# A change to a kernel

A Trainium2 kernel in raw Bass. Each change is traced through the code before it is run; then its result is given, and at the end why.

## The inputs

From the reference program:

~~~python
D_MODEL = 1024
BATCH = 1
SEQ = 256
DEPTH = 2
HEAD_DIM = 64
FOX_HEADS = 8
SB_HEADS = 8
DIFF_HEADS = 4
DIFF_VDIM = 2 * HEAD_DIM
FOX_WIDTH = FOX_HEADS * HEAD_DIM
SB_WIDTH = SB_HEADS * HEAD_DIM
DIFF_QK_WIDTH = DIFF_HEADS * 2 * HEAD_DIM
DIFF_V_WIDTH = DIFF_HEADS * DIFF_VDIM
BRANCH_WIDTH = 512
N_BRANCHES = 3
Q_BLOCK = 128
FFN_DIM = 3584
N_EXPERTS = 8
TOP_K = 2
RMS_EPS = 1e-6
ALIBI_MAX_BIAS = 8.0
N_DENSE = (DEPTH + 1) // 2
N_MOE = DEPTH // 2
SPLIT_SIZES = (FOX_WIDTH, FOX_WIDTH, FOX_WIDTH, FOX_HEADS,
               SB_WIDTH, SB_WIDTH, SB_WIDTH,
               DIFF_QK_WIDTH, DIFF_QK_WIDTH, DIFF_V_WIDTH,
               N_BRANCHES * D_MODEL)
IN_DIM = sum(SPLIT_SIZES)
kernel_name = 'hybrid_fox_stickbreak_diffattn_moe_block'
_drawn_inputs = setup_inputs
def setup_inputs(seed: int = 0) -> dict:
    key = jax.random.key(seed)
    ks = jax.random.split(key, 20)
    f32 = jnp.float32
    def nrm(k, shape, s):
        return jax.random.normal(k, shape, f32) * s
    return {
        'x': nrm(ks[0], (BATCH, SEQ, D_MODEL), 1.0),
        'c': nrm(ks[1], (BATCH, D_MODEL), 1.0),
        'w_ada': nrm(ks[2], (DEPTH, 2, D_MODEL, 3 * D_MODEL), D_MODEL ** -0.5),
        'b_ada': nrm(ks[3], (DEPTH, 2, 3 * D_MODEL), 0.01),
        'norm_g': 1.0 + nrm(ks[4], (DEPTH, 4, D_MODEL), 0.02),
        'w_in': nrm(ks[5], (DEPTH, D_MODEL, IN_DIM), D_MODEL ** -0.5),
        'fox_f_bias': 2.0 + nrm(ks[6], (DEPTH, FOX_HEADS), 0.5),
        'diff_lambda': nrm(ks[7], (DEPTH, 4, HEAD_DIM), 0.1),
        'diff_subln_g': 1.0 + nrm(ks[8], (DEPTH, DIFF_VDIM), 0.02),
        'w_branch': nrm(ks[9], (DEPTH, N_BRANCHES, BRANCH_WIDTH, D_MODEL), BRANCH_WIDTH ** -0.5),
        'w_out': nrm(ks[10], (DEPTH, D_MODEL, D_MODEL), D_MODEL ** -0.5),
        'ffn_w_gate': nrm(ks[11], (N_DENSE, D_MODEL, FFN_DIM), D_MODEL ** -0.5),
        'ffn_w_up': nrm(ks[12], (N_DENSE, D_MODEL, FFN_DIM), D_MODEL ** -0.5),
        'ffn_w_down': nrm(ks[13], (N_DENSE, FFN_DIM, D_MODEL), FFN_DIM ** -0.5),
        'moe_router': nrm(ks[14], (N_MOE, D_MODEL, N_EXPERTS), D_MODEL ** -0.5),
        'moe_w_gate': nrm(ks[15], (N_MOE, N_EXPERTS, D_MODEL, FFN_DIM), D_MODEL ** -0.5),
        'moe_w_up': nrm(ks[16], (N_MOE, N_EXPERTS, D_MODEL, FFN_DIM), D_MODEL ** -0.5),
        'moe_w_down': nrm(ks[17], (N_MOE, N_EXPERTS, FFN_DIM, D_MODEL), FFN_DIM ** -0.5),
    }
def setup_inputs(seed=0):
    import zlib
    import numpy as np
    out = dict(_drawn_inputs(seed))
    spreads = {}
    factors = {}
    for name, (base, spread) in spreads.items():
        noise = np.random.default_rng([zlib.crc32(name.encode()), seed]).standard_normal(out[name].shape)
        drawn = base * np.exp(spread * noise) if base else spread * noise
        out[name] = __import__('jax').numpy.asarray(drawn.astype(out[name].dtype))
    for name, factor in factors.items():
        out[name] = (out[name] * factor).astype(out[name].dtype)
    return out
~~~

## The kernel

This version passes the check below. Parts that the changes do not touch are left out, as marked.

~~~python
import math
from contextlib import ExitStack
import concourse.bass as bass
from concourse import mybir
F32 = mybir.dt.float32
F32R = mybir.dt.float32r
I32 = mybir.dt.int32
ACT = mybir.ActivationFunctionType
ALU = mybir.AluOpType
AX = mybir.AxisListType
P = 128
D = 1024
SEQ = 256
TILES = SEQ // P
KC = D // P
HEAD = 64
NE = 8
FFN = 3584
NB = 512
UC = 2
FB = FFN // NB
HALF = D // NB
FOX, SB, DIFF = range(3)
EPS = 1e-6
MASKED = -float(2 ** 100)
FAR = -1e38
RAW = 6
SPLIT = 4
AHEAD = SPLIT - 1
ADA = 2
MIX_UNITS = 80
STEP_UNITS = 12
PASS_UNITS = STEP_UNITS * FB
MAX_OVER = 3
COLS = 1 + NE + MAX_OVER + 1
W_OFF = {}
_at = 0
for _name, _w in (("q0", 512), ("k0", 512), ("v0", 512), ("ff", 8), ("q1", 512), ("k1", 512),
                  ("v1", 512), ("q2", 512), ("k2", 512), ("v2", 512), ("gl", 3 * D)):
    W_OFF[_name] = _at
    _at += _w
# ... lines 42 to 49 stand in the diff
    UNITS += [(_j, c, c == 0, c + UC == _k) for c in range(0, _k, UC)]
for _lo in (0, 4):
    for _c in range(HALF):
        UNITS += [(len(JOBS) - 2 + _c, c, c == 0, c + UC == KC) for c in (_lo, _lo + UC)]
assert len(UNITS) == MIX_UNITS
JOB_END = {u[0]: i for i, u in enumerate(UNITS)}
HEADS = [(FOX, h) for h in range(8)] + [(SB, h) for h in range(8)] + [(DIFF, h) for h in range(4)]
SCORE_AT = [13, 14, 16, 17, 19, 20, 22, 23] + [26, 27, 29, 30, 32, 33, 35, 36] + [39, 42, 45, 48]
def mixer_events():
    ev = [(0, "ff"), (1, "logf"), (2, "lam"), (3, "cum"), (4, "cumT"), (4, "lam2")]
    for n in range(3):
        e = 12 * n
        ev += [(e + 3, "evac", 3 * n), (e + 7, "evac", 3 * n + 1), (e + 11, "evac", 3 * n + 2)]
        ev += [(e + 5, "qkT", n, 0, 0), (e + 6, "qkT", n, 0, 1), (e + 9, "qkT", n, 1, 0), (e + 10, "qkT", n, 1, 1)]
    for k, at in enumerate(SCORE_AT):
        late = HEADS[k][0] == DIFF
# ... lines 66 to 78 stand in the diff
T_AT = {key: i for i, key in enumerate(T_USES)}
NT = len(T_USES)
NH = len(HEADS)
ADA_MIX = {0: [(0, 2), (1, 0), (1, 1), (1, 2)], 1: [(2, 2), (3, 0), (3, 1), (3, 2)]}
MIX_PIECES = 4 * KC
FFN_PIECES = 2 * KC
PIECE_AT = [2 + 2 * i for i in range(MIX_PIECES)]
PIECE_LEAD = AHEAD + 2
def region(s, part):
    return part if part < 2 else 2 + s % 2
def build(nc, x, c, w_ada, b_ada, norm_g, w_in, fox_f_bias, diff_lambda, diff_subln_g, w_branch,
          w_out, ffn_w_gate, ffn_w_up, ffn_w_down, moe_router, moe_w_gate, moe_w_up, moe_w_down, out):
    lam_init = [0.8 - 0.6 * math.exp(-0.3 * layer) for layer in range(2)]
    ctx = ExitStack()
    with ctx:
        def sb(name, shape, dt=F32, into=ctx):
            return into.enter_context(nc.sbuf_tensor(name, shape, dt))
        def sem(name):
            return ctx.enter_context(nc.semaphore(name))
        xs = sb("xs", [P, TILES, D])
        h = sb("h", [P, TILES, D])
        hT_hi = sb("hT_hi", [P, KC, SEQ], F32R)
        hT_lo = sb("hT_lo", [P, KC, SEQ], F32R)
        raw = sb("raw", [P, RAW, UC, NB])
        w_hi = sb("w_hi", [P, SPLIT, UC, NB], F32R)
        w_lo = sb("w_lo", [P, SPLIT, UC, NB], F32R)
        ada_piece = sb("ada_piece", [P, ADA, D])
        ada_sum = sb("ada_sum", [P, 4, D])
        ada_bias = sb("ada_bias", [P, D])
        mod_scale = sb("mod_scale", [P, D])
# ... lines 109 to 126 left out
        qkT = sb("qkT", [P, 2, 2, 4, SEQ], into=mix)
        staged = sb("staged", [P, TILES, NB], into=mix)
        oT_hi = sb("oT_hi", [P, 4, SEQ], F32R, into=mix)
        oT_lo = sb("oT_lo", [P, 4, SEQ], F32R, into=mix)
        o_rows = sb("o_rows", [P, 2, TILES, NB], into=mix)
        probs = sb("probs", [P, 2, 3 * P], into=mix)
        probsT = sb("probsT", [P, 2, 3 * P], into=mix)
# ... lines 134 to 187 left out
        ps = ctx.enter_context(nc.psum_tensor("ps", [P, 8, NB], F32))
# ... lines 189 to 191 left out
        hi_ready, lo_ready, unit_used = sem("hi_ready"), sem("lo_ready"), sem("unit_used")
# ... lines 193 to 203 left out
        job_read, merged_ready = sem("job_read"), sem("merged_ready")
# ... lines 205 to 210 left out
        t_filled, t_half, t_read = sem("t_filled"), sem("t_half"), sem("t_read")
# ... lines 212 to 233 left out
        MIX_AT = [0, MIX_UNITS + PASS_UNITS]
# ... lines 235 to 240 left out
            const, step, pas = u
            return step * STEP_UNITS + pas * PASS_UNITS + const
        def landings(u):
            const, step, pas = u
            return step * (16 * STEP_UNITS // RAW) + pas * (16 * PASS_UNITS // RAW) + 16 * (const // RAW + 1)
        def chunks(w):
            return w.rearrange("(c p) n -> p c n", p=P)
        def unit_source(layer, i):
            j, c0, _, _ = UNITS[i]
            kind, n, col = JOBS[j]
            if kind == "br":
                w, at = w_branch[layer, n], NB * col
            elif kind == "out":
                w, at = w_out[layer], NB * col
            elif kind == "gl":
                w, at = w_in[layer], W_OFF["gl"] + n * D + NB * col
            else:
                w, at = w_in[layer], W_OFF[f"{kind}{n}"]
            return chunks(w)[:, c0:c0 + UC, at:at + NB]
        def pair(j):
            return (j % 2) * 2 if j < len(JOBS) - 2 else 2 * JOBS[j][2]
        def half_rows(tile, n0=0):
            return tile.rearrange("p (a n) -> p a n", a=HALF)
        def y_banks(t):
            return ps[:, 0:4, :].rearrange("p (c t) n -> p t c n", t=TILES)[:, t]
        def by_chunk(tile):
            return tile.rearrange("p (a c) k -> p a (c k)", a=HALF)
        def by_tile(hT, c0=0, nc_=KC):
            return hT[:, c0:c0 + nc_, :].rearrange("p c (t k) -> p t c k", t=TILES)
        def ada_rows(s):
            return w_ada[s // 2, s % 2].rearrange("(p k) n -> k p n", k=KC)
# ... lines 272 to 280 stand in the diff
            def load_unit(u, src):
                if not (isinstance(u[1], int) and isinstance(u[2], int) and place(u) < RAW):
                    sp.wait_ge(lo_ready, place(u) - RAW + 1)
                sp.dma_start(raw[:, u[0] % RAW], src).then_inc(raw_landed[u[0] % RAW], 16)
            def load_piece(p, s, part, c0):
                if not (isinstance(p[1], int) and p[0] + p[1] < ADA):
                    sp.wait_ge(ada_used, p[1] + (p[0] - ADA + 1))
                w = ada_rows(s)
                row = w[c0] if isinstance(c0, int) else w[bass.ds(c0, 1)].rearrange("o p n -> p (o n)")
                sp.dma_start(ada_piece[:, p[0] % ADA], row[:, part * D:(part + 1) * D]
                             ).then_inc(ada_landed[p[0] % ADA], 16)
            def load_bias(k, s, part):
                if k:
                    sp.wait_ge(bias_used, k)
                sp.dma_start(ada_bias[0:1, :], b_ada[s // 2, s % 2:s % 2 + 1, part * D:(part + 1) * D]
                             ).then_inc(bias_landed, 16)
            def load_g(s):
                sp.wait_ge(scale_ready, s + 1)
                if s < 3:
                    sp.dma_start(g_pre[:], rows_of_g((s + 1) // 2, 2 * ((s + 1) % 2))).then_inc(gpre_landed, 16)
                if s:
                    sp.wait_ge(gate_ready, s)
                sp.dma_start(g_post[:], rows_of_g(s // 2, 2 * (s % 2) + 1)).then_inc(gpost_landed, 16)
            def mixer(layer):
                p = 0
                for i in range(MIX_UNITS):
                    if i == RAW:
                        if layer:
                            sp.wait_ge(unit_used, MIX_AT[1])
                        else:
                            sp.wait_ge(start_used, 2 * KC)
# ... lines 312 to 327 left out
                    load_unit((MIX_AT[layer] + i, 0, 0), unit_source(layer, i))
# ... lines 329 to 371 left out
            sp.wait_ge(unit_used, FFN_AT[1])
# ... lines 373 to 389 left out
        def _(pool):
# ... lines 391 to 396 left out
            own(nc.gpsimd.affine_select(out=ident[:], in_=ident[:], compare_op=ALU.not_equal, fill=1.0,
                                        base=0, pattern=[[-1, P]], channel_multiplier=1))
            own(nc.gpsimd.affine_select(out=tri[:], in_=ones[:], compare_op=ALU.is_ge, fill=0.0,
                                        base=0, pattern=[[1, P]], channel_multiplier=-1))
            nc.gpsimd.affine_select(out=tri_strict[:], in_=ones[:], compare_op=ALU.is_gt, fill=0.0,
                                    base=0, pattern=[[1, P]], channel_multiplier=-1).then_inc(consts_ready, 1)
            for layer in range(2):
                if layer:
                    pool.wait_ge(unit_used, MIX_AT[1])
# ... lines 406 to 410 left out
                own(nc.gpsimd.affine_select(out=pick[:, 0:1], in_=pick[:, 0:1], compare_op=ALU.is_ge, fill=0.0,
                                            base=7, pattern=[[0, 1]], channel_multiplier=-1))
                own(nc.gpsimd.affine_select(out=pick[:, 1:2], in_=pick[:, 1:2], compare_op=ALU.is_ge, fill=0.0,
                                            base=-8, pattern=[[0, 1]], channel_multiplier=1))
                own(nc.gpsimd.affine_select(out=pick[:, 1:2], in_=pick[:, 1:2], compare_op=ALU.is_ge, fill=0.0,
                                            base=15, pattern=[[0, 1]], channel_multiplier=-1))
                for m, op in enumerate((ALU.is_ge, ALU.is_gt)):
                    own(nc.gpsimd.affine_select(out=maskf[:, m * P:(m + 1) * P], in_=zeros[:, 0:P], compare_op=op,
                                                fill=MASKED, base=0, pattern=[[-1, P]], channel_multiplier=1))
                for b in range(TILES):
                    at = distf[:, b * P:(2 * b + 1) * P]
                    own(nc.gpsimd.iota(at, pattern=[[1, (b + 1) * P]], base=-b * P, channel_multiplier=-1,
                                       allow_small_or_imprecise_dtypes=True))
                    own(nc.gpsimd.affine_select(out=at, in_=at, compare_op=ALU.is_ge, fill=MASKED, base=b * P,
# ... lines 425 to 433 left out
            pool.wait_ge(unit_used, FFN_AT[1])
# ... lines 435 to 437 left out
            own(nc.gpsimd.iota(slots[:], pattern=[[1, P]], base=0, channel_multiplier=0,
                               allow_small_or_imprecise_dtypes=True))
            own(nc.gpsimd.iota(rank[:], pattern=[[0, TILES], [-1, NE]], base=NE, channel_multiplier=0,
                               allow_small_or_imprecise_dtypes=True))
            nc.gpsimd.iota(index[:], pattern=[[1, NE]], base=0, channel_multiplier=0,
                           allow_small_or_imprecise_dtypes=True).then_inc(moeconst_ready, 1)
        @block.tensor
        def _(pe):
            mm = nc.tensor.matmul
            def unit(u, banks, stationary, c0, opens, closes):
                s = u[0] % SPLIT
                pe.wait_ge(lo_ready, place(u) + 1)
                for t, bank in enumerate(banks):
                    for k in range(UC):
                        hi, lo = stationary(t, c0 + k)
                        mm(bank, hi, w_hi[:, s, k], start=opens and k == 0, stop=False)
                        mm(bank, hi, w_lo[:, s, k], start=False, stop=False)
                        last = mm(bank, lo, w_hi[:, s, k], start=False, stop=closes and k == UC - 1)
                return last.then_inc(unit_used, 1)
            def of(hi, lo):
                return lambda t, c: (hi[:, c, t * P:(t + 1) * P], lo[:, c, t * P:(t + 1) * P])
# ... lines 459 to 462 left out
            def close(s):
# ... lines 464 to 466 left out
                elif s == 1:
# ... lines 468 to 488 left out
            def mixer(layer):
# ... lines 490 to 493 left out
                def event(e):
                    what, key = e[1], e[1:]
                    if what == "ff":
                        take_t(key)
                        pe.wait_ge(wff_ready, layer + 1)
                        for t in range(TILES):
                            for k in range(KC):
                                hi, lo = of(hT_hi, hT_lo)(t, k)
                                o = psT[:, 8 * t:8 * t + 8]
                                mm(o, hi, wff_hi[:, k], start=k == 0, stop=False)
                                mm(o, hi, wff_lo[:, k], start=False, stop=False)
                                last = mm(o, lo, wff_hi[:, k], start=False, stop=k == KC - 1)
                        last.then_inc(t_filled, 1)
                    elif what == "cum":
# ... lines 508 to 512 left out
                    elif what == "cumT":
# ... lines 514 to 518 left out
                    elif what == "qkT":
                        _, _, n, qk, t = e
                        take_t(key)
                        pe.wait_ge(job_read, job_reads(layer, 3 * n + qk))
# ... lines 523 to 526 left out
                    elif what == "scores":
                        scores(e[2])
                    elif what == "probsT":
# ... lines 530 to 540 left out
                    elif what == "values":
                        values(e[2])
                    elif what == "oT":
# ... lines 544 to 553 left out
                    elif what == "mergedT":
                        half = e[2]
                        pe.wait_ge(merged_ready, 6 * layer + 5 + half)
                        if half == 0:
# ... lines 558 to 561 left out
                        for t in range(TILES):
                            for k in range(4):
                                last = nc.tensor.transpose(
                                    ps[:, 4 + 2 * half + t, k * P:(k + 1) * P],
                                    h[:, t, half * NB + k * P:half * NB + (k + 1) * P], ident[:])
                        last.then_inc(mT_filled, 1)
                def scores(k):
# ... lines 569 to 577 left out
                    if k in (0, 8, 16):
                        pe.wait_ge(t_read, uses0 + T_AT[("qkT", branch, 1, 1)] + 1)
# ... lines 580 to 582 left out
                    for m in range(maps):
                        bank = ps[:, 4 + (m if branch == DIFF else k % 2)]
                        for b in range(TILES):
# ... lines 586 to 592 left out
                            elif branch == SB:
                                mm(diag, ident_r[:], mask_r[:, 1], start=True, stop=False, skip_group_check=True)
                            else:
                                mm(o, slope_r[:, hd], dist_r[:, b * P:b * P + keys], start=True, stop=False,
                                   skip_group_check=True)
                            half = m if branch == DIFF else hd % 2
                            chunk = hd if branch == DIFF else hd // 2
                            rows = slice(half * HEAD, (half + 1) * HEAD)
                            last = mm(o, qkT[rows, n, 0, chunk, b * P:(b + 1) * P], qkT[rows, n, 1, chunk, 0:keys],
                                      start=False, stop=True, skip_group_check=True)
                    last.then_inc(scores_done, 1)
                def values(k):
                    branch, hd = HEADS[k]
                    n = branch % 2
                    pe.wait_ge(t_read, uses0 + T_AT[("probsT", k)] + 1)
                    if k:
                        pe.wait_ge(o_ready, heads0 + k)
                    if branch == FOX and k == 0:
                        pe.wait_ge(job_read, job_reads(layer, 2))
                    if branch == SB and k == 8:
                        pe.wait_ge(job_read, job_reads(layer, 5))
                    if branch == DIFF and k == 16:
                        pe.wait_ge(job_read, job_reads(layer, 8))
                    width, at = (P, (k % 2) * 2 * P) if branch == DIFF else (HEAD, (k % 4) * P)
                    for b in range(TILES):
                        o = psO[:, at + b * width:at + (b + 1) * width]
                        for s in range(b + 1):
                            last = mm(o, probsT[:, k % 2, (b + s) * P:(b + s + 1) * P],
                                      values_in[:, n, s, hd * width:(hd + 1) * width], start=s == 0, stop=s == b)
                    last.then_inc(values_done, 1)
                ev = list(EVENTS)
# ... lines 624 to 630 stand in the diff
                            else:
                                pe.wait_ge(job_read, job_reads(layer, before))
                        if kind == "br":
                            pe.wait_ge(t_read, uses0 + T_AT[("oT", n, 1)] + 1)
                    if kind == "out" and opens:
# ... lines 636 to 649 stand in the diff
                tiles = range(TILES if dense else 1)
                gates = [ps[:, 4 + t] for t in tiles]
                ups = [ps[:, 6 + t] for t in tiles] if dense else [ps[:, 5]]
                downs = [[ps[:, 2 * c + t] for t in tiles] for c in range(HALF)] if dense else \
                    [[ps[:, c]] for c in range(HALF)]
                sta = of(hT_hi, hT_lo) if dense else of(xg_hi, xg_lo)
                act_sta = of(aT_hi, aT_lo)
                def steps(f):
                    return pas * FB + (g0 + 0) + f
                def wide(at, step, banks):
                    for k in range(4):
                        unit((u0 + at + k, step, pas), banks, sta, UC * k, k == 0, k == 3)
                def down(at, step, closes=False):
                    for c in range(HALF):
                        for k in range(2):
                            last = unit((u0 + at + 2 * c + k, step, pas), downs[c], act_sta, UC * k, False,
                                        closes and k == 1)
                    return last
                def turn(f):
                    pe.wait_ge(act_done, steps(f) + 1)
                    for t in tiles:
                        for k in range(4):
                            last = nc.tensor.transpose(ups[t][:, k * P:(k + 1) * P], act_s[:, t, k * P:(k + 1) * P],
                                                       ident[:])
                    last.then_inc(aT_filled, 1)
                wide(0, 0, gates)
                if not (isinstance(pas, int) and pas == 0 and g0 == 0):
                    pe.wait_ge(aT_ready, steps(0))
                wide(4, 0, ups)
                if not dense:
# ... lines 680 to 689 left out
                with pe.Fori(1, FB) as f:
                    wide(8, f - 1, gates)
# ... lines 692 to 727 left out
            for t in range(TILES):
                o = ps[:, 0, t * NE:(t + 1) * NE]
                for k in range(KC):
                    hi, lo = of(hT_hi, hT_lo)(t, k)
                    mm(o, hi, wr_hi[:, k], start=k == 0, stop=False)
                    mm(o, hi, wr_lo[:, k], start=False, stop=False)
                    last = mm(o, lo, wr_hi[:, k], start=False, stop=k == KC - 1)
# ... lines 735 to 756 left out
        def _(act):
            own = Own(act, act_own)
            go = nc.scalar.activation
            def split(u):
                const, step, pas = u
                act.wait_ge(raw_landed[const % RAW], landings(u))
                if not (isinstance(step, int) and isinstance(pas, int) and place(u) < SPLIT):
                    act.wait_ge(unit_used, place(u) - SPLIT + 1)
# ... lines 765 to 772 left out
            def rstd(col, n, width, src, junk):
                own(go(junk, src, ACT.Square, accum_out=stat[:, col:col + 1]))
                own(go(stat[:, col + 4:col + 5], stat[:, col:col + 1], ACT.Ln, bias=eps_col[:, 0:1], scale=1.0 / width))
                go(stat[:, col + 8:col + 9], stat[:, col + 4:col + 5], ACT.Exp, scale=-0.5).then_inc(rstd_ready, 1)
# ... lines 777 to 782 left out
            def norm(s):
                act.wait_ge(sums_bcast, 1 + 3 * s)
                go(half_rows(mod_shift), ps[:, 4:6], ACT.Copy).then_inc(shift_ready, 1)
                for t in range(TILES):
                    if s:
                        act.wait_ge(x_ready, 2 * (s - 1) + t + 1)
                    elif t == 0:
                        act.wait_ge(x_landed, 16)
                    rstd(2 + t, 0, D, xs[:, t], h[:, t])
                for t in range(TILES):
                    act.wait_ge(hT_filled, 2 * s + t + 1)
                    go(by_tile(hT_hi)[:, t], ps[:, 4 + 2 * t:6 + 2 * t].rearrange("p a (c k) -> p (a c) k", k=P),
                       ACT.Copy).then_inc(hT_half, 1)
            def mixer(layer):
                heads0, uses0 = NH * layer, NT * layer
                base = MIX_AT[layer]
                def job_wait(j):
                    act.wait_ge(unit_used, base + JOB_END[j] + 1)
                def event(e):
                    what = e[1]
                    if what == "logf":
# ... lines 804 to 807 left out
                    elif what == "lam":
                        act.wait_ge(lam_a, layer + 1)
                        go(lam[:, 2:4], lam[:, 0:2], ACT.Exp).then_inc(lam_b, 1)
                    elif what == "cumT":
                        act.wait_ge(t_filled, uses0 + T_AT[e[1:]] + 1)
                        go(cumT[:], psT[:, 0:SEQ], ACT.Copy).then_inc(t_read, 1)
                    elif what == "evac":
                        j = e[2]
                        kind, n, _ = JOBS[j]
                        job_wait(j)
                        src = ps[:, pair(j):pair(j) + 2]
                        if kind == "v":
                            go(values_in[:, n % 2], src, ACT.Copy).then_inc(job_read, 1)
                        else:
                            go(staged[:], src, ACT.Copy, scale=HEAD ** -0.5 if kind == "q" else 1.0
                               ).then_inc(job_read, 1)
                    elif what == "qkT":
                        _, _, n, qk, t = e
                        act.wait_ge(t_filled, uses0 + T_AT[e[1:]] + 1)
                        go(qkT[:, n % 2, qk, :, t * P:(t + 1) * P], psT.rearrange("p (c k) -> p c k", k=P),
                           ACT.Copy).then_inc(t_read, 1)
                    elif what == "scores" and HEADS[e[2]][0] == SB:
# ... lines 830 to 836 left out
                    elif what == "exp":
                        k = e[2]
                        branch = HEADS[k][0]
                        before = k - 1 if branch == DIFF else k - 2
                        if before >= 0:
                            act.wait_ge(t_filled, uses0 + T_AT[("probsT", before)] + 1)
                        if branch == SB:
                            act.wait_ge(loga_ready, 8 * layer + k - 7)
                            go(probs[:, k % 2], soft[:, k % 2], ACT.Exp).then_inc(exp_done, 1)
                            return
                        act.wait_ge(max_ready, 12 * layer + (k + 1 if branch == FOX else k - 7))
                        for m in range(2 if branch == DIFF else 1):
                            bank, buf = (4 + m, m) if branch == DIFF else (4 + k % 2, k % 2)
                            for b in range(TILES):
                                at = slice(b * P, b * P + (b + 1) * P)
                                col = 2 * m + b
                                last = go(probs[:, buf, at], ps[:, bank, at], ACT.Exp,
                                          bias=hstat[:, k % 4, col:col + 1],
                                          accum_out=hstat[:, k % 4, 4 + col:5 + col])
                        last.then_inc(exp_done, 1)
                    elif what == "probsT":
                        k = e[2]
                        act.wait_ge(t_filled, uses0 + T_AT[e[1:]] + 1)
                        go(probsT[:, k % 2], psT[:, 0:3 * P], ACT.Copy).then_inc(t_read, 1)
                    elif what == "oT":
                        _, _, n, t = e
                        act.wait_ge(t_filled, uses0 + T_AT[e[1:]] + 1)
                        go(by_tile(oT_hi, 0, 4)[:, t], psT.rearrange("p (c k) -> p c k", k=P), ACT.Copy
                           ).then_inc(t_half, 1)
                    elif what == "diffscale":
# ... lines 867 to 875 stand in the diff
                        go(staged[:], ps[:, pair(j):pair(j) + 2], ACT.Sigmoid).then_inc(job_read, 1)
# ... lines 877 to 883 stand in the diff
                act.wait_ge(small_landed, 64 * (layer + 1))
                go(wff_hi[:], wff[:], ACT.Copy).then_inc(wff_half, 1)
                act.wait_ge(mixconst_ready, layer + 1)
                for b in range(4):
                    go(slope_r[:, b], ident[:], ACT.Copy, scale=2.0 ** (-2 * (b + 1)))
                go(dist_r[:], distf[:], ACT.Copy)
                go(mask_r[:], maskf.rearrange("p (m k) -> p m k", m=2), ACT.Copy).then_inc(mask_ready, 1)
                limit = base + MIX_UNITS + (AHEAD if layer == 0 else 0)
                for e in EVENTS:
                    split_to(min(base + e[0] + 1 + AHEAD, limit))
                    event(e)
                split_to(limit)
            def ffn(u0, pas, g0, dense):
                n = TILES if dense else 1
                gates = ps[:, 4:4 + n]
                ups = ps[:, 6:8] if dense else ps[:, 5:6]
                def steps(f):
                    return pas * FB + g0 + f
                def silu(f, at, step):
                    act.wait_ge(unit_used, place((u0 + at, step, pas)))
                    if not (isinstance(f, int) and dense):
                        act.wait_ge(act_done, steps(f))
                    go(gate_s[:, 0:n], gates, ACT.Silu).then_inc(silu_done, 1)
                def turned(f):
                    act.wait_ge(aT_filled, steps(f) + 1)
                    for t in range(n):
                        last = go(by_tile(aT_hi, 0, 4)[:, t], ups[:, t].rearrange("p (c k) -> p c k", k=P), ACT.Copy)
                    last.then_inc(aT_half, 1)
                def splits(at, step, k):
                    for i in range(k):
                        split((u0 + at + i, step, pas))
                if not dense:
                    splits(0, 0, AHEAD)
                    act.wait_ge(unit_used, place((u0, 0, pas)))
# ... lines 918 to 942 left out
            act.wait_ge(unit_used, MIX_UNITS)
# ... lines 944 to 947 left out
            split_to(MIX_AT[1] + AHEAD)
            use_exp_ln()
            act.wait_ge(unit_used, MIX_AT[1])
# ... lines 951 to 954 left out
            act.wait_ge(unit_used, FFN_AT[1])
# ... lines 956 to 971 left out
            act.wait_ge(unit_used, passes * PASS_UNITS + FFN_AT[1])
# ... lines 973 to 976 left out
        def _(dve):
            own = Own(dve, dve_own)
            tt, ts, stt = nc.vector.tensor_tensor, nc.vector.tensor_scalar, nc.vector.scalar_tensor_tensor
            copy = nc.vector.tensor_copy
            reduce = nc.vector.tensor_reduce
            def split(u):
                dve.wait_ge(hi_ready, place(u) + 1)
                tt(w_lo[:, u[0] % SPLIT], raw[:, u[0] % RAW], w_hi[:, u[0] % SPLIT].bitcast(F32), ALU.subtract
# ... lines 985 to 990 left out
            def piece(p, s, part, c0, bias=None):
# ... lines 992 to 998 left out
                col = c_silu[:, c0:c0 + 1] if isinstance(c0, int) else c_cur[:, 0:1]
                ins = stt(total, w, col, total if bias is None else ada_bias[:], ALU.mult, ALU.add)
# ... lines 1001 to 1004 left out
            def close(s):
                dve.wait_ge(sums_bcast, 3 + 3 * s)
                dve.wait_ge(gpost_landed, 16 * (s + 1))
                tt(half_rows(mod_gate), ps[:, 6:8], half_rows(g_post), ALU.mult).then_inc(gate_ready, 1)
                dve.wait_ge(gate_ready, s + 1)
                dve.wait_ge(rstd_ready, 4 + 4 * s)
                for t in range(TILES):
                    y = y_banks(t) if s < 3 else half_rows(y_acc[:, t])
                    own(stt(half_rows(h[:, t]), y, stat[:, 8 + t:9 + t], half_rows(mod_gate), ALU.mult, ALU.mult))
                    tt(xs[:, t], xs[:, t], h[:, t], ALU.add).then_inc(x_ready, 1)
            def norm(s):
# ... lines 1016 to 1020 left out
                for t in range(TILES):
                    dve.wait_ge(rstd_ready, 4 * s + t + 1)
                    own(stt(h[:, t], xs[:, t], stat[:, 10 + t:11 + t], mod_scale[:], ALU.mult, ALU.mult))
                    tt(h[:, t], h[:, t], mod_shift[:], ALU.add).then_inc(h_ready, 1)
                for t in range(TILES):
                    dve.wait_ge(hT_half, 2 * s + t + 1)
                    tt(by_tile(hT_lo)[:, t], ps[:, 4 + 2 * t:6 + 2 * t].rearrange("p a (c k) -> p (a c) k", k=P),
                       by_tile(hT_hi)[:, t].bitcast(F32), ALU.subtract).then_inc(hT_ready, 1)
            def mixer(layer):
                heads0, uses0 = NH * layer, NT * layer
                base = MIX_AT[layer]
                def event(e):
                    what = e[1]
                    if what == "ff":
                        dve.wait_ge(t_filled, uses0 + T_AT[e[1:]] + 1)
                        tt(fgate[:, 0], psT[:, 0:16].rearrange("p (t n) -> p t n", t=TILES),
# ... lines 1037 to 1039 left out
                    elif what == "lam":
                        own(tt(tail[:, 0:P].rearrange("p (a n) -> p a n", a=2), dl[:, 0::2], dl[:, 1::2], ALU.mult))
# ... lines 1042 to 1045 left out
                        stt(fgate[:, 3], fgate[:, 0], 0.0, fgate[:, 2], ALU.min, ALU.subtract).then_inc(logf_ready, 1)
                    elif what == "cum":
# ... lines 1048 to 1053 left out
                    elif what == "lam2":
                        dve.wait_ge(lam_b, layer + 1)
                        own(tt(lam[:, 4:5], lam[:, 3:4], lam[:, 2:3], ALU.subtract))
                        own(ts(lam[:, 5:6], lam[:, 4:5], -lam_init[layer], None, ALU.add))
                        own(ts(subln[:], subln[:], 1.0 - lam_init[layer], None, ALU.mult))
                    elif what == "scores":
                        k = e[2]
                        branch = HEADS[k][0]
                        if branch == SB:
# ... lines 1063 to 1070 left out
                            tt(soft[:, k % 2], z, tail[:], ALU.subtract).then_inc(loga_ready, 1)
# ... lines 1072 to 1080 left out
                    elif what == "combine":
# ... lines 1082 to 1094 left out
                        last.then_inc(comb_done, 1)
                    elif what == "values":
                        k = e[2]
                        branch, hd = HEADS[k]
                        width, at = (P, (k % 2) * 2 * P) if branch == DIFF else (HEAD, (k % 4) * P)
                        src = psO[:, at:at + 2 * width].rearrange("p (t n) -> p t n", t=TILES)
                        dst = o_rows[:, branch % 2, :, hd * width:(hd + 1) * width]
                        if branch == FOX:
                            s = hstat[:, k % 4]
                            dve.wait_ge(exp_done, heads0 + k + 1)
                            own(nc.vector.reciprocal(s[:, 8:10], s[:, 4:6]))
                            dve.wait_ge(values_done, heads0 + k + 1)
                            tt(dst, src, s[:, 8:10].unsqueeze(2).to_broadcast([P, TILES, HEAD]), ALU.mult
                               ).then_inc(o_ready, 1)
                        else:
                            dve.wait_ge(values_done, heads0 + k + 1)
                            copy(dst, src).then_inc(o_ready, 1)
                    elif what == "diffnorm":
                        dve.wait_ge(o_ready, heads0 + NH)
                        own(tt(values_in[:, 1], o_rows[:, 0], o_rows[:, 0], ALU.mult))
                        reduce(dstat[:, 0], values_in[:, 1].rearrange("p t (n k) -> p (t n) k", k=P), AX.X, ALU.add
                               ).then_inc(dsum_ready, 1)
                    elif what == "diffscale":
                        dve.wait_ge(drstd_ready, layer + 1)
                        o = o_rows[:, 0].rearrange("p t (n k) -> p (t n) k", k=P)
                        own(tt(o, o, dstat[:, 1].unsqueeze(2).to_broadcast([P, 8, P]), ALU.mult))
                        tt(o, o, subln[:].unsqueeze(1).to_broadcast([P, 8, P]), ALU.mult).then_inc(dscaled, 1)
                    elif what == "oT":
                        _, _, n, t = e
                        dve.wait_ge(t_half, 6 * layer + 2 * n + t + 1)
                        tt(by_tile(oT_lo, 0, 4)[:, t], psT.rearrange("p (c k) -> p c k", k=P),
# ... lines 1126 to 1133 stand in the diff
                            tt(dst, br, staged[:], ALU.mult).then_inc(merged_ready, 1)
                        else:
                            own(tt(staged[:], br, staged[:], ALU.mult))
                            tt(dst, dst, staged[:], ALU.add).then_inc(merged_ready, 1)
# ... lines 1138 to 1147 stand in the diff
                limit = base + MIX_UNITS + (AHEAD if layer == 0 else 0)
                p = 0
                for i in range(MIX_UNITS):
                    split_to(min(base + i + 1 + AHEAD, limit))
                    for e in EVENTS:
                        if e[0] == i:
                            event(e)
                    while p < MIX_PIECES and PIECE_AT[p] <= i:
                        s, part = ADA_MIX[layer][p // KC]
                        piece((PIECE0[2 * layer] + p, 0), s, part, p % KC,
                              BIAS0[2 * layer] + p // KC if p % KC == 0 else None)
                        p += 1
            def ffn(u0, pas, g0, dense):
                n = TILES if dense else 1
                ups = ps[:, 6:8] if dense else ps[:, 5:6]
                def steps(f):
                    return pas * FB + g0 + f
                def splits(at, step, k):
                    for i in range(k):
                        split((u0 + at + i, step, pas))
                def product(f, at, step):
                    dve.wait_ge(silu_done, steps(f) + 1)
                    dve.wait_ge(unit_used, place((u0 + at, step, pas)))
                    tt(act_s[:, 0:n], gate_s[:, 0:n], ups, ALU.mult).then_inc(act_done, 1)
                def turned(f):
                    dve.wait_ge(aT_half, steps(f) + 1)
                    for t in range(n):
                        last = tt(by_tile(aT_lo, 0, 4)[:, t], ups[:, t].rearrange("p (c k) -> p c k", k=P),
                                  by_tile(aT_hi, 0, 4)[:, t].bitcast(F32), ALU.subtract)
                    last.then_inc(aT_ready, 1)
# ... lines 1178 to 1208 left out
            def gathered_low():
                tt(by_chunk(xg_lo), ps[:, 6:8], by_chunk(xg_hi).bitcast(F32), ALU.subtract).then_inc(xg_ready, 1)
            def gather_sum(pas):
# ... lines 1212 to 1214 left out
                for t in range(TILES):
                    dve.wait_ge(scattered, pas * 2 + t + 1)
                    dst = half_rows(y_acc[:, t])
                    stt(dst, ps[:, 2 + 4 * t:4 + 4 * t], cur_w[:, t:t + 1], dst, ALU.mult, ALU.add).then_inc(summed, 1)
# ... lines 1219 to 1227 left out
            def routing():
                bc = lambda col: col.unsqueeze(2).to_broadcast([P, TILES, NE])
                own(copy(rt[:, 0], ps[:, 0, 0:2 * NE].rearrange("p (t e) -> p t e", t=TILES)))
                for a in range(2):
                    logits, equal, first, hot = rt[:, 5 * a], rt[:, 5 * a + 1], rt[:, 5 * a + 2], rt[:, 5 * a + 3]
                    own(reduce(rs[:, 2 * a], logits, AX.X, ALU.max))
                    own(tt(equal, logits, bc(rs[:, 2 * a]), ALU.is_equal))
                    own(tt(first, equal, rank[:], ALU.mult))
                    own(reduce(rs[:, 2 * a + 1], first, AX.X, ALU.max))
                    own(tt(hot, first, bc(rs[:, 2 * a + 1]), ALU.is_equal))
                    if a == 0:
                        own(stt(rt[:, 5], hot, FAR, logits, ALU.mult, ALU.add))
                tt(rs[:, 4], rs[:, 2], rs[:, 0], ALU.subtract).then_inc(wdiff_ready, 1)
                tt(route[:, 1], rt[:, 3], rt[:, 8], ALU.add).then_inc(sel_ready, 1)
# ... lines 1242 to 1244 left out
                own(tt(rs[:, 8], rs[:, 5], rs[:, 7], ALU.mult))
                tt(rt[:, 4], rt[:, 3], bc(rs[:, 7]), ALU.mult)
                own(tt(rt[:, 9], rt[:, 8], bc(rs[:, 8]), ALU.mult))
                tt(route[:, 2], rt[:, 4], rt[:, 9], ALU.add)
# ... lines 1249 to 1256 left out
                for j in range(MAX_OVER):
                    own(stt(rt[:, 12 + j, 0], rt[:, 11, 0], float(j + 1), rt[:, 10, 0], ALU.is_equal, ALU.mult))
                    own(tt(rt[:, 12 + j, 1], rt[:, 12 + j, 0], index[:], ALU.mult))
                    own(reduce(expert_f[:, j:j + 1], rt[:, 12 + j, 1], AX.X, ALU.add))
                    own(tt(rt[:, 16:19].rearrange("p q t e -> p (q t) e"), flat,
# ... lines 1262 to 1287 left out
            split_to(MIX_AT[1] + AHEAD)
# ... lines 1289 to 1294 left out
            tt(wr_lo[:], wr[:], wr_hi[:].bitcast(F32), ALU.subtract).then_inc(wr_ready, 1)
# ... lines 1296 to 1309 left out
def kernel(**inputs):
# ... lines 1311 to 1316 left out
    for name in _INS:
        a = _np.ascontiguousarray(inputs[name])
        arrays[f"in_{name}_dram"] = a
        args.append(nc.dram_tensor(f"in_{name}_dram", a.shape, _mybir.dt.from_np(a.dtype), kind="ExternalInput").ap())
    for i, (shape, dtype) in enumerate(_OUTS):
        dt = _mybir.dt.from_np(_np.dtype(dtype))
        args.append(nc.dram_tensor(f"out_{i}_dram", shape, dt, kind="ExternalOutput").ap())
# ... lines 1324 to 1326 left out
~~~

## The check

Each version is built for the chip and then run in the instruction-level simulator with its race detector on. The run must end, and the outputs must be finite and agree with the reference within bounds. A version can fail by a data race, a semaphore race, a deadlock, NaN or inf, wrong values, a read of memory that it has not written, or a refusal by the build. The simulator fills memory that was never written with NaN and refuses most reads of bytes that still belong to an earlier tile.

## Change 1, to the kernel above

~~~diff
--- before.py
+++ after.py
@@ -42,8 +42,8 @@
 JOBS = [(kind, n, 0) for n in range(3) for kind in "qkv"]
 for _n in range(3):
     for _c in range(HALF):
-        JOBS += [("br", _n, _c), ("gl", _n, _c)]
-JOBS += [("out", 0, 0), ("out", 0, 1)]
+        JOBS += [("gl", _n, _c), ("br", _n, _c)]
+JOBS += [("out", 0, 1), ("out", 0, 0)]
 UNITS = []
 for _j, (_kind, _n, _c) in enumerate(JOBS[:-2]):
     _k = 4 if _kind == "br" else KC
@@ -66,13 +66,14 @@
         ev += [(at, "scores", k), (at + 1, "exp", k), (at + 3 + late, "probsT", k), (at + 5 + late, "values", k)]
         if late:
             ev.append((at + 2, "combine", k))
-    ev += [(29, "oT", 0, 0), (30, "oT", 0, 1), (44, "oT", 1, 0), (45, "oT", 1, 1)]
-    ev += [(55, "diffnorm"), (56, "diffscale"), (58, "oT", 2, 0), (59, "oT", 2, 1)]
+    ev += [(29, "oT", 0, 0), (30, "oT", 0, 1), (47, "oT", 1, 0), (48, "oT", 1, 1)]
+    ev += [(55, "diffnorm"), (56, "diffscale"), (59, "oT", 2, 0), (60, "oT", 2, 1)]
     for n in range(3):
         for c in range(HALF):
+            ev.append((JOB_END[9 + 4 * n + 2 * c], "gates", n, c))
             ev.append((JOB_END[9 + 4 * n + 2 * c + 1], "merge", n, c))
     ev += [(69, "mergedT", 0), (75, "mergedT", 1)]
-    order = {"evac": 0, "merge": 0, "values": 2, "probsT": 3, "oT": 4, "qkT": 5, "scores": 6}
+    order = {"evac": 0, "gates": 0, "merge": 0, "values": 2, "probsT": 3, "oT": 4, "qkT": 5, "scores": 6}
     return sorted(ev, key=lambda x: (x[0], order.get(x[1], 1)))
 EVENTS = mixer_events()
 T_USES = [e[1:] for e in EVENTS if e[1] in ("ff", "cum", "cumT", "qkT", "probsT", "oT")]
@@ -272,9 +273,9 @@
         def rows_of_g(layer, k):
             return norm_g[layer, k:k + 1, :].partition_broadcast(P)
         def job_reads(layer, j):
-            return 15 * layer + (j + 1 if j < 9 else 9 + (j - 8) // 2)
+            return 15 * layer + (j + 1 if j < 9 else 9 + (j - 7) // 2)
         def merges(layer, j):
-            return 6 * layer + (j - 9) // 2 + 1
+            return 6 * layer + (j - 8) // 2
         block = ctx.enter_context(nc.Block())
         @block.sync
         def _(sp):
@@ -624,7 +625,7 @@
                 for i, (j, c0, opens, closes) in enumerate(UNITS):
                     kind, n, col = JOBS[j]
                     if opens:
-                        before = {len(JOBS) - 2: j - 1, len(JOBS) - 1: j - 3}.get(j, j - 2)
+                        before = j - 2
                         if before >= 0:
                             if JOBS[before][0] == "br":
                                 pe.wait_ge(merged_ready, merges(layer, before))
@@ -636,14 +637,9 @@
                         pe.wait_ge(mT_ready, 2 * layer + 1)
                     if kind == "out" and c0 == 4:
                         pe.wait_ge(mT_ready, 2 * layer + 2)
-                    if kind == "br" or (kind == "out" and c0 < 4):
-                        sta, first = of(oT_hi, oT_lo), c0
-                    elif kind == "out":
-                        sta, first = of(hT_hi, hT_lo), c0 - 4
-                    else:
-                        sta, first = of(hT_hi, hT_lo), c0
+                    sta = of(oT_hi, oT_lo) if kind == "br" else of(hT_hi, hT_lo)
                     b0 = pair(j)
-                    unit((MIX_AT[layer] + i, 0, 0), [ps[:, b0], ps[:, b0 + 1]], sta, first, opens, closes)
+                    unit((MIX_AT[layer] + i, 0, 0), [ps[:, b0], ps[:, b0 + 1]], sta, c0, opens, closes)
                     while ev and ev[0][0] == i:
                         event(ev.pop(0))
             def ffn(u0, pas, g0, dense):
@@ -867,9 +863,9 @@
                         act.wait_ge(dsum_ready, layer + 1)
                         own(go(dstat[:, 1], dstat[:, 0], ACT.Ln, bias=eps_col[:, 0:1], scale=1.0 / P))
                         go(dstat[:, 1], dstat[:, 1], ACT.Exp, scale=-0.5).then_inc(drstd_ready, 1)
-                    elif what == "merge":
+                    elif what == "gates":
                         _, _, n, col = e
-                        j = 9 + 4 * n + 2 * col + 1
+                        j = 9 + 4 * n + 2 * col
                         job_wait(j)
                         if n or col:
                             act.wait_ge(merged_ready, 6 * layer + 2 * n + col)
@@ -877,7 +873,7 @@
                     elif what == "mergedT":
                         half = e[2]
                         act.wait_ge(mT_filled, 2 * layer + half + 1)
-                        dst = by_tile(hT_hi, 0, 4) if half else by_tile(oT_hi, 0, 4)
+                        dst = by_tile(hT_hi, 4 * half, 4)
                         for t in range(TILES):
                             last = go(dst[:, t], ps[:, 4 + 2 * half + t].rearrange("p (c k) -> p c k", k=P), ACT.Copy)
                         last.then_inc(mT_half, 1)
@@ -1126,8 +1122,9 @@
                            by_tile(oT_hi, 0, 4)[:, t].bitcast(F32), ALU.subtract).then_inc(t_read, 1)
                     elif what == "merge":
                         _, _, n, col = e
-                        j = 9 + 4 * n + 2 * col
-                        dve.wait_ge(job_read, job_reads(layer, j + 1))
+                        j = 9 + 4 * n + 2 * col + 1
+                        dve.wait_ge(job_read, job_reads(layer, j - 1))
+                        dve.wait_ge(unit_used, base + JOB_END[j] + 1)
                         br = ps[:, pair(j):pair(j) + 2]
                         dst = h[:, :, col * NB:(col + 1) * NB]
                         if n == 0:
@@ -1138,10 +1135,10 @@
                     elif what == "mergedT":
                         half = e[2]
                         dve.wait_ge(mT_half, 2 * layer + half + 1)
-                        hi, lo = (hT_hi, hT_lo) if half else (oT_hi, oT_lo)
                         for t in range(TILES):
-                            last = tt(by_tile(lo, 0, 4)[:, t], ps[:, 4 + 2 * half + t].rearrange("p (c k) -> p c k", k=P),
-                                      by_tile(hi, 0, 4)[:, t].bitcast(F32), ALU.subtract)
+                            last = tt(by_tile(hT_lo, 4 * half, 4)[:, t],
+                                      ps[:, 4 + 2 * half + t].rearrange("p (c k) -> p c k", k=P),
+                                      by_tile(hT_hi, 4 * half, 4)[:, t].bitcast(F32), ALU.subtract)
                         last.then_inc(mT_ready, 1)
                 dve.wait_ge(wff_half, layer + 1)
                 tt(wff_lo[:], wff[:], wff_hi[:].bitcast(F32), ALU.subtract).then_inc(wff_ready, 1)
~~~

### Trace

1. The hunks in order.
- JOBS: each gl/br pair becomes gl then br; the out jobs become column 1, then column 0. This affects weight order, `pair` banks and JOB_END.
- mixer_events: oT of branch 1 moves from 44/45 to 47/48, and oT of branch 2 from 58/59 to 59/60. A "gates" event is added at the end of each gl job.
- `job_reads` and `merges` are renumbered (`job_read`, `merged_ready`).
- PE: `before = j - 2` everywhere; out units take hT with `c0`.
- Act: sigmoid moves to "gates"; mergedT writes `hT_hi` at chunk `4 * half`.
- DVE: merge waits `job_read` and `unit_used`; mergedT writes `hT_lo`.

2. Unit numbers. Jobs 0..8 take 4 units each, 0..35. Each gl/br pair takes 4+2. Job 9 (gl) is units 36-39 and job 10 (br) 40-41. Pair m has gl ending at 39+6m and br at 41+6m. The last pair is job 19 at 66-69 and job 20 at 70-71. Out: job 21 takes 72,73 and 76,77; job 22 takes 74,75 and 78,79. The total is 80, so the assert holds. `unit_source` reads the same UNITS and JOBS, so `raw` receives weights in the new order.

3. Banks. gl jobs are odd, so `pair` gives 2,3; br jobs are even and get 0,1. Job 21 has column 1, giving `2 * JOBS[j][2]` = 2, banks 2,3; job 22 gets 0,1. `y_banks` reads "(c t)", so column 0 is in 0,1 and column 1 in 2,3. Both agree.

4. Do the `before` waits free the right banks?
- Job 9 waits on job 7 (banks 2,3), `job_reads` 8.
- Job 10 waits on job 8 (v2, banks 0,1), value 9.
- Job 11 waits on job 9: 9+(9-7)//2 = 10, the first gates read after nine evacs.
- Job 12 waits on `merges(10)` = 1.
- Job 20 waits on `merges(18)` = 5.
- Job 21 waits on `job_reads(19)` = 15, the last gates.
- Job 22 waits on `merges(20)` = 6.

Every count names the last reader of the banks about to be opened. Act reading 2,3 during br units, and DVE reading 0,1 during gl units, stay in separate banks, which is what the Trainium skill's PSUM page asks for between engines.

5. `staged`: can the earlier gates overwrite live data? The first gates event, at 39, does `job_wait(9)`, unit_used 40. The last PE readers are the qkT transposes at 33/34, before unit 39 on PE. The skill's TensorE page states that matmuls start and complete in program order, and a PE transpose is a matmul in transpose mode, so they are done. Later gates wait `merged_ready` at `6 * layer + 2 * n + col`: 1 for n0c1, 5 for n2c1, i.e. the preceding merge. That merge's increment is on its final read of `staged`. Closed.

6. DVE merge: is its PSUM operand complete? Act's gates no longer imply that br is done. The added `dve.wait_ge(unit_used, base + JOB_END[j] + 1)` with j = 10 asks 42, covering unit 41. `base` is defined in the DVE mixer. `job_reads(layer, j - 1)` gives 10 for job 9 and 15 for job 19, both the correct gates. Only one PSUM tensor input is used (`br`); `staged` is SBUF.

7. `oT_hi`/`oT_lo` are single-buffered. Branch 0 br jobs now read them in units 40,41 and 46,47. The branch 1 transposes are issued after unit 47, and act writes only after their `t_filled`, so unit 47's reads have completed. Branch 1 br ends at 58,59; oT(2,0) follows unit 59. Left at 44 or 58, these would have overwritten live data; the moves match. The first new readers are units 52 and 64, guarded by `t_read` for ("oT", n, 1) at events 48 and 60.

8. psT order. T_AT is rebuilt from EVENTS. Around the move the uses are probsT 17 at 46, oT(1,0) at 47, oT(1,1) at 48, probsT 18 at 49. `take_t` serializes use of psT, although its body is left out. At 48, values(17) precedes oT and scores(19) by `order`; its threshold is probsT 17, already passed. The oT source waits in lines 544 to 553 are left out; their data, `o_rows[:, 1]`, is last written by SB values at 41, and DIFF writes `o_rows[:, 0]`, so later transposes lose nothing.

9. mergedT into hT: who still reads chunks 0..3? The last gl job is 66-69. PE issues half 0's transposes after unit 69, and act waits `mT_filled` on the last of them; every hT reader has then completed. Units 70,71 use oT. DVE writes `hT_lo` after `mT_half`. Half 1, after unit 75, writes chunks 4..7; units 72-75 read only 0,2 and their successors. Units 76-79 start at c0 4 and wait `mT_ready` 2. Coverage of chunks 0..7 is complete. The waits at lines 558 to 561 are left out, but banks 4-7 and event numbers 69/75 are unchanged.

10. Is h ready for the transposes? Half 0 waits merged_ready 5 (n2c0, event 65), half 1 waits 6 (event 71). Columns 0 and 1 of `h` match those merges.

11. Could engines block one another at 69..75?
- At 69 act splits through unit 72, needing 69 units used; PE reaches unit 69 because DVE split it at i=66.
- Gates at 69 needs unit_used 70 and merged 5, both earlier.
- PE's mergedT needs merged 5; act copies, and DVE follows at 69.
- Units 70,71 were split by DVE at 67 and 68. DVE's merge at 71 needs unit 71 and job_read 15.
- Unit 72 needs job_read 15 and mT_ready 1; unit 74 needs merged 6.

Middle trip, 45-47: gates n0c1 needs merged 1 from 41, and DVE at 47 needs unit 47, whose low part was split at i=44. At 59, DVE merges, then serves oT(2,0); PE unit 60 needs job_read 13, from gates at 57. No cycle appears.

12. Layer 1. The new waits carry `base` = 164, `15 * layer` and `6 * layer`, with 15 reads and 6 merges per layer, so the counts continue exactly. Norm's later rewrite of hT waits `hT_filled`, behind the out units on PE.

13. Weighing. The riskiest new access is act writing hT chunks 0..3 at 69 while PE still has mixer units to run; it is closed by `mT_filled`, with gl finished at unit 69. No fault was met in the printed lines; the forecast is that the version passes.

Verdict before the run: it passes the check (chance of passing: 91 in 100).

### Result

The version passed the check.

## Why change 1 passed

A near version failed with a data race:

~~~text
RaceCondition: Single-core race (core 0)
WRITE(oT_hi) without proper synchronization with prior op READ(oT_hi) which is PE instruction #902, but this WRITE is only synchronized with PE instructions through #887.
Prior Instruction I-2634 :  PE Matmult out=[dt.float32@ps_set+512:[[4096, 128], [1, 512]]] in=[dt.float32r@w_hi_set+2048:[[4096, 128], [1, 512]], dt.float32r@oT_hi_set+128:[[1024, 128], [1, 128]]] start_tensor_calc=True stop_tensor_calc=False tile_size=(128, 128) tile_position=(0, 0) 
[cut]
~~~

From that version to this one (the hunks that bear on the fault; 3 others are left out):

~~~diff
--- before.py
+++ after.py
@@ -67,6 +67,6 @@
         if late:
             ev.append((at + 2, "combine", k))
-    ev += [(29, "oT", 0, 0), (30, "oT", 0, 1), (44, "oT", 1, 0), (45, "oT", 1, 1)]
-    ev += [(55, "diffnorm"), (56, "diffscale"), (58, "oT", 2, 0), (59, "oT", 2, 1)]
+    ev += [(29, "oT", 0, 0), (30, "oT", 0, 1), (47, "oT", 1, 0), (48, "oT", 1, 1)]
+    ev += [(55, "diffnorm"), (56, "diffscale"), (59, "oT", 2, 0), (60, "oT", 2, 1)]
     for n in range(3):
         for c in range(HALF):
~~~

The easiest place to break was the single `oT_hi`/`oT_lo` pair. Putting gl before br moves branch 0's second br job to units 46 and 47. Act's copy into `oT_hi` waits only on `t_filled`, that is, on the transposes of its own "oT" event. With `(47, "oT", 1, 0), (48, "oT", 1, 1)` PE issues those transposes after unit 47. By the TensorE page matmuls start and complete in program order, so unit 47's reads are finished before the write.

The near version kept 44 and 45. Its message names a matmul that opens a group, in bank 1 (+512), weight slot 2 (+2048), chunk 0 of tile 1: this fits unit 46. The message gives only the buffer of the write; likely it is act's copy for `oT` 1, 1. After that event's last transpose come eight DIFF score matmuls, then unit 46, whose seventh matmul opens tile 1: 8 + 7 = 15 = 902 − 887.

In the original order br was units 36, 37, 42 and 43, so the events at 44 and 45 came after every branch 0 reader. The rule comes from the code (one buffer, one wait), the skill page (PE order) and the message (pair unordered).

On a chip. No chip run of this version is shown, and a pass in the simulator leaves that open.

The trace in hindsight. Step 7 decided it: it places branch 0's reads at units 40, 41, 46 and 47, the refill after unit 47, and forecasts that events left at 44 would overwrite live data. The near run reported a race on that buffer. Recounted, the next br readers are units 52 and 64, after events 48 and 60, as written. Steps 7 to 9 lean partly on left-out lines: the bodies of `take_t`, the "oT" transposes and the mergedT waits. The pass settles in the simulator that psT order, the banks and the waits traced in step 11 hold.

To carry over. When a reorder of jobs delays the readers of a single-buffered operand, recount their last unit, and check that the refill's wait covers that unit's last matmul or a PE matmul or transpose issued after it.
